# A change to a kernel

A Trainium2 kernel in raw Bass. Each change is traced through the code before it is run; then its result is given, and at the end why.

## The inputs

From the reference program:

~~~python
D_MODEL = 1024
BATCH = 1
SEQ = 256
DEPTH = 1
D_RNN = D_MODEL
RNN_BLOCKS = 16
RNN_BLOCK_W = D_RNN // RNN_BLOCKS
CONV_W = 4
LRU_C = 8.0
HEAD_DIM = 64
N_Q_HEADS = D_MODEL // HEAD_DIM
N_KV_HEADS = 4
GQA_GROUP = N_Q_HEADS // N_KV_HEADS
WINDOW = 128
ATTN_BLOCK = WINDOW
ROPE_THETA = 10000.0
Q_W = N_Q_HEADS * HEAD_DIM
KV_W = N_KV_HEADS * HEAD_DIM
D_FF = 4 * D_MODEL
PLE_DIM = 256
NORM_EPS = 1e-6
IN_WIDTHS = [D_RNN, D_RNN, Q_W, KV_W, KV_W, D_MODEL, D_MODEL]
IN_TOTAL = int(sum(IN_WIDTHS))
SPLIT_IDX = [int(v) for v in np.cumsum(IN_WIDTHS)[:-1]]
CHUNK = 64
Q_BLOCK = 128
MLA_HEADS = 8
Q_LORA = 384
KV_LORA = 256
NOPE_DIM = 64
ROPE_DIM = 32
V_DIM = 64
POOL_WIDTH = 512
POOL_WINDOWS = (2, 4, 8, 16)
N_POOL_GROUPS = len(POOL_WINDOWS)
POOL_GROUP_DIM = POOL_WIDTH // N_POOL_GROUPS
MEM_LEN = 256
MEM_HEADS = 4
MEM_HEAD_DIM = D_MODEL // MEM_HEADS
N_GROUPS = 4
EXPERTS_PER_GROUP = 8
N_EXPERTS = N_GROUPS * EXPERTS_PER_GROUP
EXPERT_FF = 256
TOP_K = 2
def setup_inputs(seed=0):
    out = dict(first_inputs(seed))
    for name, value in second_inputs(seed + 1).items():
        if name != "x":
            out[name + "_2"] = value
    return out
def setup_inputs(seed=0):
    import zlib
    import numpy as np
    out = dict(_drawn_inputs(seed))
    spreads = {}
    factors = {'g_mix': 4.034,
     'conv_b': 2.882,
     'b_rg': 8.0,
     'b_ig': 8.0,
     'q_gain': 5.504,
     'k_gain': 8.0,
     'sinks': 4.079,
     'g_ple': 8.0,
     'mix_norm_g_2': 6.359,
     'q_norm_g_2': 8.0,
     'kv_norm_g_2': 8.0,
     'xattn_norm_g_2': 8.0,
     'mem_norm_g_2': 8.0,
     'ffn_norm_g_2': 2.837,
     'b_router_group_2': 34.766,
     'b_router_expert_2': 12.628,
     'final_norm_g_2': 7.957}
    for name, (base, spread) in spreads.items():
        noise = np.random.default_rng([zlib.crc32(name.encode()), seed]).standard_normal(out[name].shape)
        drawn = base * np.exp(spread * noise) if base else spread * noise
        out[name] = __import__('jax').numpy.asarray(drawn.astype(out[name].dtype))
    for name, factor in factors.items():
        out[name] = (out[name] * factor).astype(out[name].dtype)
    return out
~~~

## The kernel

This version passes the check below. Parts that the changes do not touch are left out, as marked.

~~~python
from contextlib import ExitStack
import numpy as np
import concourse.bass as bass
from concourse import mybir
ALU = mybir.AluOpType
ACT = mybir.ActivationFunctionType
AXX = mybir.AxisListType.X
F = mybir.dt.float32
R = mybir.dt.float32r
I32 = mybir.dt.int32
S = 256
D = 1024
# ... lines 13 to 68 left out
    def mat(name, lead, k, cols, key=None):
        nk = k // 128
        for b, (c0, w) in enumerate(cols):
# ... lines 72 to 116 left out
TURNS = [("x", 8), ("mem", 8), ("m", 8), ("mlp", 8), ("p", 2), ("ple", 8), ("mix2", 8), ("q", 3), ("k", 2), ("m2", 8), ("xa", 8),
         ("ffn", 8)]
SQUARES = [("x", 2), ("mem", 2), ("w_out", 4), ("mlp", 4), ("ple", 4), ("q", 2), ("k", 2), ("w_mix_out_2", 4), ("w_xo_2", 4)]
# ... lines 120 to 137 left out
def build(nc, A, out):
    with ExitStack() as ctx:
        S = {k: ctx.enter_context(nc.semaphore(f"s_{k}")) for k in SEMAPHORES}
        PE, ACTE, DVE, POOL, SP = nc.tensor, nc.scalar, nc.vector, nc.gpsimd, nc.sync
# ... lines 142 to 159 left out
        BT = sb("BT", 2304)
        RA = sb("RA", 2080)
        RB = sb("RB", 2048)
        RC = sb("RC", 2048)
        RDK = sb("RDK", 2048)
        RD, KT = RDK[:, 0:1024], RDK[:, 1024:2048]
        TH, TL = [sbe("th0", 2048, R), 0], [sbe("tl0", 2048, R), 0]
        WH = [sbe(f"wh{i}", SLOT, R) for i in range(NW)]
        WL = [sbe(f"wl{i}", SLOT, R) for i in range(NW)]
        TH[1], TL[1] = sbe("th1", 2048, R), sbe("tl1", 2048, R)
# ... lines 170 to 172 left out
        PB = [ctx.enter_context(nc.psum_tensor(f"pb{i}", [128, 512], F)) for i in range(8)]
        def v3(t, a, n, off=0):
            return t[:, off:off + a * n].rearrange("p (a n) -> p a n", a=a)
        def cst(name, n=None, off=0):
            o = CAT[name] + off
            return CT[:, o:o + n]
# ... lines 179 to 190 left out
        U = {key: i for i, (key, _) in enumerate(units)}
# ... lines 192 to 214 left out
        def evicted(key, n=2):
# ... lines 216 to 219 left out
        TB_, SQ = starts(TURNS), starts(SQUARES)
# ... lines 221 to 236 left out
        W = [{"mx": small(8), "nm": small(8), "dn": small(8), "sk": small(8)} for i in range(2)]
# ... lines 238 to 277 left out
        def chunk(t, c, n=1):
            return t[:, 256 * c:256 * (c + n)]
# ... lines 280 to 283 left out
        SSV = {n: (S0[:, 0:1536], RC[:, 0:1536])[n % 2] for n in range(4)}
        SSV[4], SSV[5] = S0[:, 0:1536], BT[:, 512:2048]
        AREA = {n: [S0[:, 1536:1920], RC[:, 1536:1920], BT[:, 0:384], BT[:, 384:768]] if n < 4 else
                [KT[:, 0:384], KT[:, 384:768], S0[:, 1536:1920], BT[:, 0:384]] for n in range(6)}
        DST = {n: 0 if n < 4 else 4 for n in range(6)}
        def heads_of(n):
            return [4 * (n % 4) + i for i in range(4)]
        def att_lhs(n, h, t):
            if n >= 4:
                return S1[0:96, 256 * h + 128 * t:256 * h + 128 * t + 128]
            r, c = slice(64 * (h % 2), 64 * (h % 2) + 64), (h // 2) * 256 + t * 128
            return S1[r, c:c + 128]
        def att_rhs(n, h, a, b):
            if n >= 4:
                return RC[0:96, 256 * h + a:256 * h + b]
            r, c = slice(64 * (h % 2), 64 * (h % 2) + 64), (h // 4) * 256
            return KT[r, c + a:c + b]
        def att_val(n, h, t):
            return VM[:, t, h, :] if n >= 4 else KV[:, t, 256 + 64 * (h // 4):256 + 64 * (h // 4) + 64]
# ... lines 303 to 312 left out
        def load(i):
# ... lines 314 to 322 left out
            elif m >= 0 and slot(i) in ("ga", "gb", "bt"):
                SP.wait_ge(S["turn_mm"], TB_["m2"] + 8)
# ... lines 325 to 367 left out
        def sp_main():
            SP.dma_start(v3(X, 2, D), A["x"][0].rearrange("(t p) d -> p t d", p=128)).then_inc(S["d_x"], 16)
# ... lines 370 to 414 left out
        def pe_tokens(key, r, nu, which, k0, w, ready=None, at=(), first=None):
            banks = banks_of(key)
# ... lines 417 to 433 left out
        def pe_features(key, r, nu, which, ready=None, at=()):
            banks = banks_of(key)
# ... lines 436 to 474 left out
        def pe_turn(name, src, chunks, banks=(0, 1, 2, 3), step=1, ready=None, free=None):
            for c in chunks:
                b = banks[c % len(banks)]
                if ready is not None and c % 4 == 0:
                    PE.wait_ge(*ready(c))
                if c >= len(banks):
                    PE.wait_ge(S["turn_lo"], TB_[name] + c - len(banks) + 1)
                elif free is not None:
                    for f in free(b):
                        PE.wait_ge(*f)
                for t in range(2):
                    x = src[:, t, 128 * c:128 * c + 128] if step == 1 else src[:, t, c:128 * step:step]
                    m = PE.transpose(PB[b][:, 128 * t:128 * t + 128], x, ident)
                m.then_inc(S["turn_mm"], 1)
        def pe_row(rs, b):
            for t in range(2):
                m = PE.matmul(PB[b][:, 128 * t:128 * t + 128], rs[:, t:t + 1].to_broadcast([128, 128]), ident, start=True, stop=True,
                              skip_group_check=True)
            m.then_inc(S["row_mm"], 1)
        def pe_rnn_gates(c):
# ... lines 495 to 500 left out
            for j in range(2):
                m = PE.matmul(PB[b][:, 256 * j:256 * j + 256], BLOCKS[:, j, c, :], xc, start=True, stop=True, skip_group_check=True)
# ... lines 503 to 511 left out
        def pe_turn_q(j):
            b = 2 + j % 2
            PE.wait_ge(S["kq_T"], j + 1)
            for c in range(2):
                for t in range(2):
# ... lines 517 to 530 stand in the diff
                          skip_group_check=True).then_inc(S["sc_mm"], 1)
        def pe_turn_probs(n, two, scored=0):
            SS = SSV[n].rearrange("p (h n) -> p h n", h=4)
            if two == 0:
                PE.wait_ge(S["prob"], 2 * n + 2)
# ... lines 536 to 542 stand in the diff
                    PE.wait_ge(S["pt"], 4 * n + i - 1)
                for j in range(3):
                    m = PE.transpose(PB[b][:, 128 * j:128 * j + 128], SS[:, i, 128 * j:128 * j + 128], ident)
                m.then_inc(S["pt_mm"], 1)
        def pe_values(n):
            heads = list(zip(heads_of(n), AREA[n], (0, 0, 256, 256)))
            PE.wait_ge(S["pt"], 4 * n + 4)
            if n not in (0, 4):
                PE.wait_ge(S["o_lo"], 2 * n)
            def part(h, PT, c0, key, tokens, start, stop):
                rows, c = slice(64 * (h % 2), 64 * (h % 2) + 64), c0 + 128 * tokens
                return PE.matmul(PB[3][rows, c:c + 128], att_val(n, h, key), PT[:, 128 * (key + tokens):128 * (key + tokens) + 128],
                                 start=start, stop=stop, skip_group_check=True)
            for h, PT, c0 in heads:
                part(h, PT, c0, 0, 0, c0 == 0, True)
            for h, PT, c0 in heads:
                part(h, PT, c0, 0, 1, False, False)
            for h, PT, c0 in heads:
                part(h, PT, c0, 1, 1, False, True).then_inc(S["val_mm"], 1)
        def pe_down(b):
            for r in range(2):
                i = U["w_down", b, r]
                hi, lo, _ = pe_weights(i)
                if r == 0:
                    PE.wait_ge(S["hid_lo"], 2 * b + 2)
                if b == 0 and r == 0:
                    PE.wait_ge(S["turn_lo"], TB_["mlp"] + 8)
                for h in range(2):
                    for t in range(2):
                        for k in range(2):
                            kk = 4 * (b % 2) + 2 * r + k
                            c = slice(kk * 256 + t * 128, kk * 256 + t * 128 + 128)
                            m = pe_mm3(PB[2 * t + h][:, :], TH[1][:, c], TL[1][:, c], hi[:, k, 512 * h:512 * h + 512],
# ... lines 576 to 579 left out
        def pe_pool():
# ... lines 581 to 583 left out
            for g in range(4):
                PE.matmul(PB[2 + g // 2][:, 256 * (g % 2):256 * (g % 2) + 256], PW[:, g, :], UP[:, g, 16:272], start=(g % 2 == 0), stop=True,
                          skip_group_check=True).then_inc(S["pool_mm"], 1)
        def pe_turn2(q, src):
            if q == 0:
                PE.wait_ge(S["qrope2"], 2)
                PE.wait_ge(S["row"], 2)
                PE.wait_ge(S["turn_lo"], TB_["k"] + 2)
# ... lines 592 to 602 left out
        def pe_m_scores(h):
# ... lines 604 to 607 left out
            elif h == 0:
                PE.wait_ge(S["turn_lo"], TB_["xa"] + 8)
# ... lines 610 to 636 left out
        def pe_main():
# ... lines 638 to 654 left out
            for b in range(2):
# ... lines 656 to 660 left out
                if b == 0:
                    PE.wait_ge(S["d_rows"], 224)
                    PE.wait_ge(S["turn_lo"], TB_["x"] + 8)
# ... lines 664 to 677 left out
                        pe_rnn_gates(6 + r)
            for b in range(4):
                for r in range(2):
                    pe_tokens(("gates", b), r, 2, 0, 0, 512, None, {4: pe_turn_k} if (b, r) == (0, 1) else ())
# ... lines 682 to 705 stand in the diff
                    pe_tokens(("w_rnn_proj", b), r, 2, 1, 0, 512, (lambda kk: (S["y_lo"], kk // 2 + 1)) if b == 0 else None,
                              at_proj[b, r])
            for b in range(4):
                for r in range(2):
                    if b < 2:
                        pe_features(("w_xkv_2", b), r, 2, 0, turned("mem") if b == 0 else None, at_xkv[b, r])
                    else:
                        pe_tokens(("w_xkv_2", b), r, 2, 0, 0, 512, None, at_xkv[b, r])
            def turn_m(chunks):
                pe_turn("m", v3(GA, 2, 1024), chunks, ready=lambda c: (S["merged"], 2 if c < 4 else 4),
                        free=lambda b: [(S["pt"], 16), (S["o_lo"], 8)])
            def turn_x(name, before, chunks, free=None, **how):
                pe_turn(name, v3(X, 2, D), chunks, ready=lambda c: evicted((before, c // 4)), free=free, **how)
            for b in range(2):
                for r in range(2):
                    pe_tokens(("w_attn_proj", b), r, 2, 1, 0, 512, (lambda kk: (S["o_lo"], kk + 1)) if b == 0 else None,
                              {2: lambda: pe_values(3)} if (b, r) == (0, 0) else ())
                    if (b, r) == (1, 0):
                        turn_m(range(4))
            for b in range(2):
                for r in range(2):
                    pe_tokens(("w_out", b), r, 2, 0, 0, 512, turned("m") if b == 0 else None,
                              {4: lambda: turn_m(range(4, 8))} if (b, r) == (0, 0) else ())
                    if (b, r) == (1, 0):
                        turn_x("mlp", "w_out", range(4), free=lambda b: [(S["turn_lo"], TB_["m"] + 5 + b)])
# ... lines 731 to 741 left out
            def turn_ple(chunks):
                pe_turn("ple", v3(X, 2, D), chunks, banks=(0, 2, 1, 3), ready=lambda c: (S["mlp_x"], 2 if c < 4 else 4),
                        free=lambda b: [(S["mlp_x"], 2 if b % 2 == 0 else 4)])
# ... lines 745 to 747 left out
            def turn_mix2(chunks):
                pe_turn("mix2", v3(X, 2, D), chunks, ready=lambda c: (S["ple_x"], 2 if c < 4 else 4),
                        free=lambda b: [(S["turn_lo"], TB_["ple"] + 8)])
# ... lines 751 to 760 left out
            def row_mix2():
                PE.wait_ge(*scaled("mix2"))
                PE.wait_ge(S["turn_lo"], TB_["mix2"] + 8)
                pe_row(rs_of["mix2"], 0)
            def turn_q(c):
                if c == 0:
                    PE.wait_ge(*evicted(("lat", 0)))
                    PE.wait_ge(S["turn_lo"], TB_["mix2"] + 8)
                pe_turn("q", QL, (c,), banks=(2, 3))
            def turn_k(c):
                if c == 0:
                    PE.wait_ge(*evicted(("lat", 1)))
                pe_turn("k", kvn_src, (c,), banks=(2, 3), free=lambda b: [(S["turn_lo"], TB_["q"] + 3)])
            pe_features(("lat", 2), 0, 2, 0, None, {1: lambda: turn_q(0), 2: lambda: turn_q(1), 4: lambda: turn_q(2), 5: row_mix2})
            pe_features(("lat", 2), 1, 2, 0, None, {1: lambda: turn_k(0), 2: lambda: turn_k(1)})
            for b in range(2):
                pe_tokens(("w_q_up_2", b), 0, 1, 1, 0, 384, (lambda kk: (S["turn_lo"], TB_["q"] + kk + 1)) if b == 0 else None)
            for b in range(2):
# ... lines 779 to 790 stand in the diff
                        (3, 1): {1: lambda: pe_turn_probs(5, 1), 5: lambda: pe_values(5)}}
            for b in range(4):
                for r in range(2):
# ... lines 794 to 796 left out
            def turn_m2(chunks):
                pe_turn("m2", v3(GB, 2, 1024), chunks, ready=lambda c: (S["merged"], 6 if c < 4 else 8),
                        free=lambda b: [(S["pt"], 24), (S["o_lo"], 12)])
            pe_tokens(("w_attn_branch_2", 0), 0, 1, 1, 4, 512, lambda kk: (S["o_lo"], 8 + kk - 3))
            pe_tokens(("w_attn_branch_2", 1), 0, 1, 1, 4, 512, None, {5: lambda: turn_m2(range(4))})
            for b in range(2):
                for r in range(2):
                    pe_tokens(("w_mix_out_2", b), r, 2, 1, 0, 512, turned("m2") if b == 0 else None,
                              {4: lambda: turn_m2(range(4, 8))} if (b, r) == (0, 0) else ())
                    if (b, r) == (1, 0):
                        turn_x("xa", "w_mix_out_2", range(4), free=lambda b: [(S["turn_lo"], TB_["m2"] + 5 + b)])
# ... lines 808 to 856 left out
            PE.matmul(PB[1][:, 32:96].rearrange("p (a n) -> p a n", a=2), UO[:, 128:256], both_tiles, start=False, stop=False,
                      skip_group_check=True)
            PE.matmul(PB[1][:, 64:96], UO[:, 128:256], MK[:, 32:64], start=False, stop=True, skip_group_check=True).then_inc(S["rank_mm"], 1)
# ... lines 860 to 871 left out
        def act_turn(name, chunks, gain, which, scale=1.0, c0=0, banks=(0, 1, 2, 3), free=None):
            for c in chunks:
                b = banks[c % len(banks)]
                ACTE.wait_ge(S["turn_mm"], TB_[name] + c + 1)
# ... lines 876 to 892 left out
        def act_copy_pair(key, dst, func=ACT.Copy, scale=1.0):
# ... lines 894 to 905 left out
        def act_rnn_gates(c):
# ... lines 907 to 919 left out
            for dst, k in ((S1, sp4n), (S0, sp8n)):
                ACTE.activation(chunk(dst, c), T1, ACT.Exp, bias=k[:, c:c + 1], scale=k[:, c:c + 1]).then_inc(S["gate_a"], 1)
# ... lines 922 to 927 left out
        def act_gelu_square(j):
# ... lines 929 to 936 left out
            ACTE.activation(GT_[j % 2], chunk(RB, 2 * j, 2), ACT.Square, scale=float(np.sqrt(0.044715))).then_inc(S["gelu_sq"], 1)
# ... lines 938 to 940 left out
        def act_rnn_out(j):
            ACTE.wait_ge(S["rnn_y"], j + 1)
            ACTE.activation(chunk(TH[1], 2 * j, 2), chunk(RB, 2 * j, 2), ACT.Copy).then_inc(S["y_hi"], 1)
        def act_turn_k():
            for j in range(2):
# ... lines 946 to 948 left out
                ACTE.activation(KT[:, 512 * j:512 * j + 512], PB[2 + j][:, :], ACT.Copy).then_inc(S["kq_T"], 1)
        def act_turn_q():
            ACTE.wait_ge(S["scan"], 8)
            for j in range(4):
                ACTE.wait_ge(S["kq_mm"], j + 3)
                ACTE.activation(S1[:, 512 * j:512 * j + 512], PB[2 + j % 2][:, :], ACT.Copy).then_inc(S["kq_T"], 1)
        def act_exps(n, *two):
            SS, w = SSV[n].rearrange("p (h n) -> p h n", h=4), W[n % 2]
            ACTE.wait_ge(S["negmax"], n + 1)
            for i in [i for x in two for i in (2 * x, 2 * x + 1)]:
                h = heads_of(n)[i]
                for t in range(2):
                    sl = SS[:, i, 0:128] if t == 0 else SS[:, i, 128:384]
# ... lines 962 to 966 left out
            ACTE.activation(W[n % 2]["sk"], W[n % 2]["sk"], ACT.Exp).then_inc(S["sk_exp"], 1)
        def act_probs(n, two):
            for i in (2 * two, 2 * two + 1):
# ... lines 970 to 976 stand in the diff
                ACTE.wait_ge(*free)
            ACTE.activation(chunk(TH[1], DST[n] + heads_of(n)[0] // 2, 2), PB[3][:, :], ACT.Copy).then_inc(S["o_hi"], 2)
        def act_m_exps(h):
            E, mm, dd = S0[:, 512 * (h % 2):512 * (h % 2) + 512], mx4[:, 2 * h:2 * h + 2], dn4[:, 2 * h:2 * h + 2]
            ACTE.wait_ge(S["xmax"], h + 1)
            if h >= 2:
                ACTE.wait_ge(S["xt_mm"], h - 1)
            for t in range(2):
# ... lines 985 to 991 left out
        def act_m_values(h):
# ... lines 993 to 995 left out
            ACTE.activation(TH[1][:, 512 * h:512 * h + 512], PB[3][:, :], ACT.Copy).then_inc(S["xo_hi"], 1)
        def act_main():
# ... lines 998 to 1010 left out
            for c in (0, 2, 4, 6):
                ACTE.wait_ge(S["turn_mm"], c + 1)
                ACTE.activation(chunk(S1, c), PB[c % 4][:, 0:256], ACT.Copy, scale=col("g_mix", c)).then_inc(S["xt_a"], 1)
            for c in (4, 6, 0, 2):
                ACTE.wait_ge(S["xt_a"], c // 2 + 1)
                ACTE.wait_ge(S["xt_d"], c // 2 + 1)
                ACTE.activation(chunk(TH[0], c, 2), chunk(S1, c, 2), ACT.Copy).then_inc(S["turn_hi"], 2)
# ... lines 1018 to 1023 left out
            for b in range(2):
                for r in range(2):
                    act_unit("x", b, r)
                    if (b, r) == (0, 0):
                        ACTE.wait_ge(S["used"], 1)
                        ACTE.wait_ge(S["turn_lo"], TB_["x"] + 8)
                        ACTE.dma_start(v3(S1, 2, D), A["mem_2"][0].rearrange("(t p) d -> p t d", p=128)).then_inc(S["d_mem"], 16)
# ... lines 1031 to 1097 left out
            ACTE.dma_start(v3(RB, 2, D), A["mem_2"][0].rearrange("(t p) d -> p t d", p=128)).then_inc(S["d_mem"], 16)
# ... lines 1099 to 1102 left out
            for t in range(2):
                ACTE.activation(v3(RB, 2, D)[:, t, :], v3(RB, 2, D)[:, t, :], ACT.Copy, scale=mrs[:, t:t + 1]).then_inc(S["mem_scaled"], 1)
            act_turn("mem", range(4), "mem_norm_g_2", 0, banks=(2, 3), free=[(S["used"], U["gates", 3, 1] + 1)])
            act_unit("w_rnn_proj", 1, 0)
            act_turn("mem", range(4, 8), "mem_norm_g_2", 0, banks=(2, 3))
# ... lines 1108 to 1113 left out
                if b < 2:
                    act_copy_pair(("w_xkv_2", b), lambda h: RA[:, (4 * b + 2 * h) * 256:(4 * b + 2 * h) * 256 + 512])
                else:
                    act_copy_pair(("w_xkv_2", b), lambda t: MV[:, t, 512 * (b - 2):512 * (b - 2) + 512])
# ... lines 1118 to 1125 stand in the diff
                act_exps(n, 1)
                act_sink(n)
# ... lines 1128 to 1136 stand in the diff
                    act_unit("w_attn_proj", b, r)
                    if (b, r) == (0, 0):
                        act_values(3)
                    if (b, r) == (1, 0):
                        ACTE.wait_ge(S["merged"], 2)
                        act_turn("m", range(4), None, 0, scale=0.5, free=[(S["used"], U["w_xkv_2", 3, 1] + 1)])
            for b in range(2):
                for r in range(2):
# ... lines 1145 to 1153 left out
                    if (b, r) == (1, 0):
                        act_turn("mlp", range(4), "g_mlp", 0, free=[(S["used"], U["w_out", 1, 0] + 1)])
                        act_resid_squares("w_out", 0)
            for b in range(9):
                if b < 8:
# ... lines 1159 to 1166 left out
                    for h in range(2):
                        c0 = 4 * (b % 2) + 2 * h
# ... lines 1169 to 1173 left out
                        ACTE.activation(chunk(TH[1], c0, 2), s, ACT.Copy).then_inc(S["hid_hi"], 1)
# ... lines 1175 to 1182 left out
            for b in range(2):
                act_unit("w_ple_proj", b, 0)
                act_turn("ple", range(4 * b, 4 * b + 4), "g_ple", 0, banks=(0, 2, 1, 3),
                         free=[(S["used"], U["w_up", 7, 1] + 1)])
# ... lines 1187 to 1323 left out
            def act_ffn(chunks):
                for c in chunks:
                    ACTE.wait_ge(S["turn_mm"], TB_["ffn"] + c + 1)
                    ACTE.activation(chunk(S1, c), PB[c % 4][:, 0:256], ACT.Copy, scale=col("ffn_norm_g_2", c)).then_inc(S["turn_hi"], 1)
# ... lines 1328 to 1338 left out
            for i in range(2):
                ACTE.activation(UO[:, 128 * i:128 * i + 128], cst("upper", 128, 128 * i), ACT.Copy).then_inc(S["const_r"], 1)
# ... lines 1341 to 1347 left out
        def pool_main():
            POOL.memset(ROW[:, :], 0.0).then_inc(S["zero"], 1)
            POOL.memset(RB[:, :], 0.0).then_inc(S["blocks_0"], 1)
# ... lines 1351 to 1353 left out
            POOL.wait_ge(S["turn_lo"], TB_["mem"] + 8)
            POOL.memset(UP[:, :, 0:16], 0.0).then_inc(S["zt"], 1)
            POOL.wait_ge(S["used"], ROUTER)
            POOL.memset(SEL0[:, :].bitcast(F).rearrange("p (a n) -> p a n", n=64)[:, :, CAP:64], 0.0).then_inc(S["zero"], 1)
# ... lines 1358 to 1363 left out
        def dve_lo(i):
# ... lines 1365 to 1367 left out
            DVE.tensor_tensor(lo_of(i), raw_of(i), hi_of(i).bitcast(F), ALU.subtract).then_inc(S["lo"], 1)
# ... lines 1369 to 1428 left out
        def dve_turn(name, chunks, gain, which, scale=1.0, c0=0, banks=(0, 1, 2, 3)):
            for c in chunks:
                DVE.wait_ge(S["turn_hi"], TB_[name] + c + 1)
                DVE.scalar_tensor_tensor(chunk(TL[which], c0 + c), PB[banks[c % len(banks)]][:, 0:256], col(gain, c) if gain else scale,
                                         chunk(TH[which], c0 + c).bitcast(F), ALU.mult, ALU.subtract).then_inc(S["turn_lo"], 1)
# ... lines 1434 to 1452 left out
        def dve_gelu_in(j):
            DVE.wait_ge(S["gelu_sq"], j + 1)
            DVE.scalar_tensor_tensor(GT_[j % 2], GT_[j % 2], 1.0, chunk(RB, 2 * j, 2), ALU.add, ALU.mult).then_inc(S["gelu_q"], 1)
# ... lines 1456 to 1459 left out
        def dve_scan(j):
# ... lines 1461 to 1466 left out
            for c in (2 * j, 2 * j + 1):
                DVE.tensor_tensor_scan(XR[:, c, 0:256], chunk(S1, c), XR[:, c, 0:256], 0.0, ALU.mult, ALU.add).then_inc(S["scan"], 1)
# ... lines 1469 to 1473 left out
        def dve_rnn_lo(j):
            DVE.wait_ge(S["y_hi"], j + 1)
            DVE.tensor_tensor(chunk(TL[1], 2 * j, 2), chunk(RB, 2 * j, 2), chunk(TH[1], 2 * j, 2).bitcast(F),
                              ALU.subtract).then_inc(S["y_lo"], 1)
# ... lines 1478 to 1482 left out
        def dve_rope(n, *steps):
# ... lines 1484 to 1493 left out
            for i in steps:
                if i < 4:
                    tb = TB[:, f0 + i].unsqueeze(2).to_broadcast([128, 2, nh, 32])
                    DVE.tensor_tensor(tmp[i], h[(0, 1, 1, 0)[i]], tb, ALU.mult).then_inc(S["rope_d"], 1)
                else:
                    j = i - 4
                    DVE.wait_ge(S["rope_d"], 4 * n + 4)
# ... lines 1501 to 1516 stand in the diff
            DVE.wait_ge(S["sc_add"], 4 * n + 4)
            dve_then(DVE.tensor_reduce(mx[:, 0:4], SS[:, :, 0:128], AXX, ALU.max))
            dve_then(DVE.tensor_reduce(mx[:, 4:8], SS[:, :, 128:384], AXX, ALU.max))
# ... lines 1520 to 1532 left out
            DVE.tensor_tensor(nm3, m3, nsnk[:, h0:h0 + 4].unsqueeze(1).to_broadcast([128, 2, 4]), ALU.min).then_inc(S["negmax"], 1)
            DVE.wait_ge(S["negmax"], n + 1)
            DVE.tensor_tensor(sk3, nm3, snk[:, h0:h0 + 4].unsqueeze(1).to_broadcast([128, 2, 4]), ALU.add).then_inc(S["sk"], 1)
        def dve_probs(n):
            SS, w = SSV[n].rearrange("p (h n) -> p h n", h=4), W[n % 2]
# ... lines 1538 to 1544 left out
            dve_after()
            for t in range(2):
                sl = SS[:, :, 0:128] if t == 0 else SS[:, :, 128:384]
                DVE.tensor_tensor(sl, sl, dn[:, 4 * t:4 * t + 4].unsqueeze(2).to_broadcast([128, 4, 128 * (t + 1)]),
                                  ALU.mult).then_inc(S["prob"], 1)
        def dve_values(n):
            c = DST[n] + heads_of(n)[0] // 2
            DVE.wait_ge(S["o_hi"], 2 * n + 2)
            DVE.tensor_tensor(chunk(TL[1], c, 2), PB[3][:, :], chunk(TH[1], c, 2).bitcast(F), ALU.subtract).then_inc(S["o_lo"], 2)
        def dve_gated(key, r, b, g, into=None):
            DVE.wait_ge(S["used"], U[key, b, r] + 1)
            for t in range(2):
                o = half(g, t, b)
                DVE.scalar_tensor_tensor(o, o, 1.0, PB[banks_of((key, b))[t]][:, :], ALU.add, ALU.mult).then_inc(evicted((key, b))[0], 1)
                if into is not None:
                    i = half(into, t, b)
# ... lines 1561 to 1579 left out
        def dve_pool_means():
            sums_ = (WA[:, 0], WB[:, 0], WA[:, 2], WB[:, 2])
            dve_after()
            for g in range(4):
                dve_then(DVE.tensor_tensor(W16[:, g], sums_[g][:, 16:32], cst("count", 16, 16 * g), ALU.mult))
                DVE.scalar_tensor_tensor(UP[:, g, 32:272], sums_[g][:, 32:272], 1.0 / (2 << g), UP[:, g, 32:272], ALU.mult,
                                         ALU.subtract).then_inc(S["pooled"], 1)
            dve_after()
            for g in range(4):
                DVE.tensor_tensor(UP[:, g, 16:32], W16[:, g], UP[:, g, 16:32], ALU.subtract).then_inc(S["pooled"], 1)
# ... lines 1590 to 1622 left out
        def dve_rope2_q():
# ... lines 1624 to 1631 left out
            DVE.tensor_tensor(a_, m0, m1, ALU.subtract).then_inc(S["qrope2"], 1)
# ... lines 1633 to 1662 left out
        def dve_m_values(h):
            DVE.wait_ge(S["xo_hi"], h + 1)
            DVE.tensor_tensor(TL[1][:, 512 * h:512 * h + 512], PB[3][:, :], TH[1][:, 512 * h:512 * h + 512].bitcast(F),
                              ALU.subtract).then_inc(S["xo_lo"], 1)
# ... lines 1667 to 1692 left out
        def dve_route():
# ... lines 1694 to 1719 left out
            DVE.tensor_tensor(eg, G, b3(gm, 4), ALU.subtract).then_inc(S["route_e"], 1)
# ... lines 1721 to 1747 left out
            def low(t, r):
                DVE.wait_ge(S["xn_hi"], t + 1)
                hi, lo = [x[:, t, 2 * r:2 * r + 2] for x in XN4]
                DVE.scalar_tensor_tensor(lo, by_chunks[:, t, 2 * r:2 * r + 2], rs_of["ffn"][:, t:t + 1], hi.bitcast(F), ALU.mult,
                                         ALU.subtract).then_inc(S["xn_lo"], 1)
# ... lines 1753 to 1755 left out
            DVE.scalar_tensor_tensor(rank, PB[1][:, 0:64], 1.0, MK[:, :].bitcast(F), ALU.add, ALU.mult).then_inc(S["rank"], 1)
# ... lines 1757 to 1775 left out
            one, two = [o.rearrange("p t g n -> p t (g n)") for o in (o1, o2)]
# ... lines 1777 to 1783 left out
        def dve_main():
            DVE.wait_ge(S["d_first"], 32)
            for c in (1, 3, 5, 7):
                DVE.wait_ge(S["turn_mm"], c + 1)
                DVE.tensor_scalar(chunk(S1, c), PB[c % 4][:, 0:256], col("g_mix", c), None, ALU.mult).then_inc(S["xt_d"], 1)
            for n, c in enumerate((4, 6, 0, 2)):
                DVE.wait_ge(S["turn_hi"], 2 * n + 2)
                DVE.tensor_tensor(chunk(TL[0], c, 2), chunk(S1, c, 2), chunk(TH[0], c, 2).bitcast(F), ALU.subtract).then_inc(S["turn_lo"], 2)
            for h in range(2):
                DVE.wait_ge(S[("hi_half", "hi")[h]], 1)
                a = slice(256 * h, 256 * h + 256)
                DVE.tensor_tensor(v3(WL[1], 4, 512)[:, :, a], v3(RAW[1], 4, 512)[:, :, a], v3(WH[1], 4, 512)[:, :, a].bitcast(F),
                                  ALU.subtract).then_inc(S[("lo_half", "lo")[h]], 1)
# ... lines 1797 to 1853 left out
            DVE.wait_ge(S["square"], SQ["mem"] + 2)
# ... lines 1855 to 1917 left out
            dve_scan(3)
            dve_rnn_lo(2)
            dve_rnn_out(3)
# ... lines 1921 to 1949 stand in the diff
            for b in range(2):
                for r in range(2):
                    if (b, r) == (0, 0):
# ... lines 1953 to 1965 left out
            for b in range(9):
                if b < 8:
# ... lines 1968 to 1971 left out
                    if b == 1:
                        dve_scale("mlp", ssq["w_out"], D, rs_of["mlp"],
                                  lambda: DVE.tensor_tensor(mlp_rs2, rs_of["mlp"], rs_of["mlp"], ALU.mult))
                    for h in range(2):
                        c0 = 4 * (b % 2) + 2 * h
# ... lines 1977 to 1980 left out
                        DVE.tensor_tensor(chunk(TL[1], c0, 2), s, chunk(TH[1], c0, 2).bitcast(F), ALU.subtract).then_inc(S["hid_lo"], 1)
# ... lines 1982 to 2033 left out
            DVE.tensor_tensor(v3(rs_of["qk"], 2, 2), v3(rs_of["qk"], 2, 2), rs_of["mix2"].unsqueeze(1).to_broadcast([128, 2, 2]),
# ... lines 2035 to 2043 left out
            dve_unit("gates2", 0, 1)
            for level in (1, 2, 3):
                dve_pool_sum(level)
# ... lines 2047 to 2062 stand in the diff
            dve_unit("gates2", 2, 1)
            dve_probs(5)
            dve_values(4)
            dve_unit("gates2", 3, 0)
# ... lines 2067 to 2111 left out
            for c in (4, 6):
                DVE.wait_ge(S["turn_mm"], TB_["ffn"] + c + 1)
                DVE.tensor_scalar(chunk(S1, c), PB[c % 4][:, 0:256], col("ffn_norm_g_2", c), None, ALU.mult).then_inc(S["turn_lo"], 1)
# ... lines 2115 to 2124 left out
        def sparse(late):
# ... lines 2126 to 2148 left out
            def pe_choose(p):
# ... lines 2150 to 2161 left out
                for t in range(2):
                    c = 512 * t + 128 * (p % PS)
                    m = PE.matmul(b[:, 64 * t:64 * t + 256], SEL0[:, c:c + 128], IW[:, 192 * t:192 * t + 256], start=(t == 0), stop=(t == 1),
                                  skip_group_check=True)
# ... lines 2166 to 2376 left out
            def dve_split_weights():
# ... lines 2378 to 2381 left out
                DVE.tensor_tensor(w[:, :, 1], v3(cw, 2, 32), w[:, :, 0].bitcast(F), ALU.subtract).then_inc(S["weights"], 1)
# ... lines 2383 to 2477 left out
        def dense(late):
# ... lines 2479 to 2486 left out
            def pe_dense():
# ... lines 2488 to 2510 left out
                for kind, p in EXPERT_ORDER:
                    if kind == "in":
                        for r in range(4):
# ... lines 2514 to 2516 left out
                            for j in range(2):
                                b = 4 + 2 * j + r // 2
                                for c in range(2):
                                    for k in range(4):
                                        x = slice((4 * (r % 2) + k) * 256, (4 * (r % 2) + k) * 256 + 256)
                                        m = PE.matmul(PB[b][:, 256 * c:256 * c + 256],
                                                      w[:, j, k, 128 * c:128 * c + 128], XT[:, x],
                                                      start=(r % 2 == 0 and k == 0 and c == 0), stop=(r % 2 == 1 and k == 3),
                                                      skip_group_check=True)
# ... lines 2526 to 2529 left out
                    else:
                        for k in range(2):
# ... lines 2532 to 2536 left out
                            for bank in range(4):
                                t, h = bank // 2, bank % 2
                                for j in range(2):
                                    kk = 2 * ((2 * p + j) % 4) + k
                                    c = slice(kk * 256 + t * 128, kk * 256 + t * 128 + 128)
                                    m = PE.matmul(PB[bank][:, :], HH[:, c], w[:, j, 512 * h:512 * h + 512],
                                                  start=(p == 0 and j == 0 and k == 0), stop=(p == NP - 1 and j == 1 and k == 1),
                                                  skip_group_check=True)
# ... lines 2545 to 2648 left out
~~~

## The check

Each version is built for the chip and then run in the instruction-level simulator with its race detector on. The run must end, and the outputs must be finite and agree with the reference within bounds. A version can fail by a data race, a semaphore race, a deadlock, NaN or inf, wrong values, a read of memory that it has not written, or a refusal by the build. The simulator fills memory that was never written with NaN and refuses most reads of bytes that still belong to an earlier tile.

## Change 1, to the kernel above

~~~diff
--- before.py
+++ after.py
@@ -517,14 +517,30 @@
                     m = PE.transpose(PB[b][:, c * 256 + t * 128:c * 256 + t * 128 + 128],
                                      QK[:, t, (2 * j + c) * 128:(2 * j + c) * 128 + 128], ident)
             m.then_inc(S["kq_mm"], 1)
-        def pe_scores(n, two):
+        def pe_scores(n):
+            if n == 0:
+                PE.wait_ge(S["kq_T"], 6)
+            else:
+                PE.wait_ge(S["sc_add"], 4 * n)
+            if n == 1:
+                PE.wait_ge(S["turn_lo"], TB_["mem"] + 8)
+            if n >= 2:
+                PE.wait_ge(S["pt"], 4 * (n - 1))
+                PE.wait_ge(S["o_lo"], 2 * (n - 1))
+            for t in (1, 0):
+                w = 128 * (t + 1)
+                for i, h in enumerate(heads_of(n)):
+                    c = w * (i // 2)
+                    m = PE.matmul(PB[i % 2 + 2 * (1 - t)][:, c:c + w], att_lhs(n, h, t), att_rhs(n, h, 0, w), start=True, stop=True,
+                                  skip_group_check=True)
+                    if i >= 2:
+                        m.then_inc(S["sc_mm"], 1)
+        def pe_scores2(n, two):
             for i in (2 * two, 2 * two + 1):
                 h, b = heads_of(n)[i], i % 2
                 if i >= 2:
                     PE.wait_ge(S["sc_add"], 4 * n + i - 1)
-                elif n not in (0, 4):
-                    if i == 0 and n not in (1, 5):
-                        PE.wait_ge(S["pt"], 4 * (n - 2) + 4)
+                elif n == 5:
                     PE.wait_ge(S["sc_add"], 4 * (n - 1) + 3 + i)
                 PE.matmul(PB[b][:, 0:128], att_lhs(n, h, 0), att_rhs(n, h, 0, 128), start=True, stop=True, skip_group_check=True)
                 PE.matmul(PB[b][:, 128:384], att_lhs(n, h, 1), att_rhs(n, h, 0, 256), start=False, stop=True,
@@ -536,7 +552,7 @@
             if scored:
                 PE.wait_ge(S["sc_add"], scored)
             for i in (2 * two, 2 * two + 1):
-                b = (2, 0)[i % 2]
+                b = i % 2
                 if i == 0 and n not in (0, 4):
                     PE.wait_ge(S["pt"], 4 * n - 1)
                 if i >= 2:
@@ -682,24 +698,21 @@
             def turn_mem(*chunks):
                 if chunks[0] == 0:
                     PE.wait_ge(S["mem_scaled"], 2)
-                pe_turn("mem", v3(RB, 2, D), chunks, banks=(2, 3), free=lambda b: [(S["kq_T"], 6)])
-            def scores_0():
-                PE.wait_ge(S["kq_T"], 6)
-                pe_scores(0, 0)
+                pe_turn("mem", v3(RB, 2, D), chunks, banks=(2, 3), free=lambda b: [(S["sc_add"], 4)])
             def values_0():
                 PE.wait_ge(S["turn_lo"], TB_["mem"] + 8)
                 pe_turn_probs(0, 0, 8)
             at_proj = {(0, 0): {4 + j: (lambda j=j: pe_turn_q(j)) for j in range(4)},
-                       (0, 1): {1: scores_0, 5: lambda: pe_scores(0, 1)},
+                       (0, 1): {2: lambda: pe_scores(0)},
                        (1, 0): {e: (lambda c=c: turn_mem(c)) for c, e in enumerate((1, 2, 4, 5))},
                        (1, 1): {e: (lambda c=c: turn_mem(4 + c)) for c, e in enumerate((1, 2, 4, 5))}}
-            at_xkv = {(0, 0): {0: lambda: pe_scores(1, 0), 4: lambda: pe_scores(1, 1)},
-                      (0, 1): {1: values_0, 5: lambda: pe_turn_probs(0, 1)},
-                      (1, 0): {1: lambda: pe_values(0), 2: lambda: pe_scores(2, 0), 5: lambda: pe_scores(2, 1)},
-                      (1, 1): {1: lambda: pe_turn_probs(1, 0, 12), 5: lambda: pe_turn_probs(1, 1)},
-                      (2, 0): {0: lambda: pe_values(1), 2: lambda: pe_scores(3, 0), 5: lambda: pe_scores(3, 1)},
-                      (2, 1): {1: lambda: pe_turn_probs(2, 0, 16), 5: lambda: pe_turn_probs(2, 1)},
-                      (3, 0): {0: lambda: pe_values(2)},
+            at_xkv = {(0, 0): {4: lambda: pe_scores(1)},
+                      (0, 1): {3: values_0, 6: lambda: pe_turn_probs(0, 1)},
+                      (1, 0): {1: lambda: pe_values(0), 5: lambda: pe_scores(2)},
+                      (1, 1): {3: lambda: pe_turn_probs(1, 0, 12), 6: lambda: pe_turn_probs(1, 1)},
+                      (2, 0): {1: lambda: pe_values(1), 5: lambda: pe_scores(3)},
+                      (2, 1): {3: lambda: pe_turn_probs(2, 0, 16), 6: lambda: pe_turn_probs(2, 1)},
+                      (3, 0): {1: lambda: pe_values(2)},
                       (3, 1): {2: lambda: pe_turn_probs(3, 0), 6: lambda: pe_turn_probs(3, 1)}}
             for b in range(2):
                 for r in range(2):
@@ -779,12 +792,12 @@
                 pe_tokens(("w_kv_up_2", b), 0, 1, 1, 4, 512, (lambda kk: (S["turn_lo"], TB_["k"] + kk - 3)) if b == 0 else None)
             def scores_4():
                 PE.wait_ge(S["t2"], 8)
-                pe_scores(4, 0)
+                pe_scores2(4, 0)
             at_gates = {(0, 0): {6: lambda: pe_turn2(0, lambda t, h: QM[:, t, 96 * h:96 * h + 96])},
                         (0, 1): {5: lambda: pe_turn2(1, lambda t, h: KC[:, t, h, :])},
                         (1, 0): {4: scores_4},
-                        (1, 1): {0: lambda: pe_scores(4, 1), 3: pe_pool, 5: lambda: pe_scores(5, 0)},
-                        (2, 0): {1: lambda: pe_scores(5, 1)},
+                        (1, 1): {0: lambda: pe_scores2(4, 1), 3: pe_pool, 5: lambda: pe_scores2(5, 0)},
+                        (2, 0): {1: lambda: pe_scores2(5, 1)},
                         (2, 1): {4: lambda: (PE.wait_ge(S["pool_lo"], 4), pe_turn_probs(4, 0, 24)),
                                  6: lambda: pe_turn_probs(4, 1)},
                         (3, 0): {1: lambda: pe_values(4), 5: lambda: pe_turn_probs(5, 0)},
@@ -970,7 +983,7 @@
                 ACTE.wait_ge(S["pt_mm"], 4 * n + i + 1)
                 if n not in (0, 4):
                     ACTE.wait_ge(S["val_mm"], 4 * n)
-                ACTE.activation(AREA[n][i], PB[(2, 0)[i % 2]][:, 0:384], ACT.Copy).then_inc(S["pt"], 1)
+                ACTE.activation(AREA[n][i], PB[i % 2][:, 0:384], ACT.Copy).then_inc(S["pt"], 1)
         def act_values(n, free=None):
             ACTE.wait_ge(S["val_mm"], 4 * n + 4)
             if free is not None:
@@ -1118,8 +1131,8 @@
             act_unit("w_xkv_2", 0, 0)
             act_probs(0, 0)
             act_unit("w_xkv_2", 0, 1)
+            act_probs(0, 1)
             act_exps(1, 0)
-            act_probs(0, 1)
             for n in (1, 2, 3):
                 act_xkv(n - 1)
                 act_unit("w_xkv_2", n, 0)
@@ -1128,9 +1141,9 @@
                 act_values(n - 1, (S["used"], U["w_rnn_proj", 1, 1] + 1) if n == 1 else None)
                 act_probs(n, 0)
                 act_unit("w_xkv_2", n, 1)
+                act_probs(n, 1)
                 if n < 3:
                     act_exps(n + 1, 0)
-                act_probs(n, 1)
             act_xkv(3)
             for b in range(2):
                 for r in range(2):
@@ -1501,16 +1514,21 @@
                     outs = [h[j]] if n < 2 else [KD.rearrange("p t (h c n) -> p t h c n", h=4, c=2)[:, :, :, c, 32 * j:32 * j + 32] for c in range(2)]
                     for o in outs:
                         DVE.tensor_tensor(o, tmp[2 * j], tmp[2 * j + 1], (ALU.subtract, ALU.add)[j]).then_inc(S["rope"], 1)
-        def dve_masked(n, two):
+        def dve_masked(n):
             SS = SSV[n].rearrange("p (h n) -> p h n", h=4)
-            if n in (2, 3) and two == 0:
+            if n in (2, 3):
                 DVE.wait_ge(S["pt_mm"], 4 * (n - 2) + 4)
+            for b, (i, w, o) in enumerate(((0, 256, 128), (1, 256, 128), (0, 128, 0), (1, 128, 0))):
+                DVE.wait_ge(S["sc_mm"], 4 * n + b + 1)
+                DVE.tensor_tensor(SS[:, i::2, o:o + w], v3(PB[b], 2, w), cst("mask1", w, o).unsqueeze(1).to_broadcast([128, 2, w]),
+                                  ALU.add).then_inc(S["sc_add"], 1)
+        def dve_masked2(n, two):
+            SS = SSV[n].rearrange("p (h n) -> p h n", h=4)
             if n == 4 and two == 0:
                 DVE.wait_ge(S["t2"], 8)
             for i in (2 * two, 2 * two + 1):
                 DVE.wait_ge(S["sc_mm"], 4 * n + i + 1)
-                DVE.tensor_tensor(SS[:, i], PB[i % 2][:, 0:384], cst("mask1" if n < 4 else "mask2", 384),
-                                  ALU.add).then_inc(S["sc_add"], 1)
+                DVE.tensor_tensor(SS[:, i], PB[i % 2][:, 0:384], cst("mask2", 384), ALU.add).then_inc(S["sc_add"], 1)
         def dve_max(n):
             SS, w = SSV[n].rearrange("p (h n) -> p h n", h=4), W[n % 2]
             mx, nm, h0 = w["mx"], w["nm"], heads_of(n)[0]
@@ -1921,29 +1939,25 @@
             dve_unit("gates", 3, 1)
             dve_rnn_lo(3)
             dve_unit("w_rnn_proj", 0, 0)
-            dve_masked(0, 0)
+            dve_masked(0)
             dve_unit("w_rnn_proj", 0, 1)
-            dve_masked(0, 1)
             dve_max(0)
             dve_turn("mem", range(4), "mem_norm_g_2", 0, banks=(2, 3))
             dve_gated("w_rnn_proj", 1, 0, GA)
             dve_unit("w_rnn_proj", 1, 0)
             dve_turn("mem", range(4, 8), "mem_norm_g_2", 0, banks=(2, 3))
-            dve_masked(1, 0)
             dve_unit("w_rnn_proj", 1, 1)
-            dve_masked(1, 1)
+            dve_masked(1)
             dve_probs(0)
             dve_max(1)
             dve_unit("w_xkv_2", 0, 0)
             dve_gated("w_rnn_proj", 1, 1, GA)
             dve_unit("w_xkv_2", 0, 1)
             for n in (1, 2, 3):
-                if n < 3:
-                    dve_masked(n + 1, 0)
                 dve_probs(n)
                 dve_values(n - 1)
                 if n < 3:
-                    dve_masked(n + 1, 1)
+                    dve_masked(n + 1)
                     dve_max(n + 1)
                 dve_unit("w_xkv_2", n, 0)
                 dve_unit("w_xkv_2", n, 1)
@@ -2047,16 +2061,16 @@
             dve_pool_means()
             dve_unit("gates2", 1, 0)
             DVE.wait_ge(S["t2"], 8)
-            dve_masked(4, 0)
-            dve_masked(4, 1)
+            dve_masked2(4, 0)
+            dve_masked2(4, 1)
             dve_unit("gates2", 1, 1)
             dve_max(4)
             for g in range(4):
                 DVE.wait_ge(S["pool_hi"], g // 2 * 2 + 2)
                 DVE.scalar_tensor_tensor(chunk(TL[1], g), PB[2 + g // 2][:, 256 * (g % 2):256 * (g % 2) + 256], col("pool_scale_2", g),
                                          chunk(TH[1], g).bitcast(F), ALU.mult, ALU.subtract).then_inc(S["pool_lo"], 1)
-            dve_masked(5, 0)
-            dve_masked(5, 1)
+            dve_masked2(5, 0)
+            dve_masked2(5, 1)
             dve_max(5)
             dve_unit("gates2", 2, 0)
             dve_probs(4)
~~~

### Trace

1. The hunks, in order.
 - `pe_scores(n)` now emits a whole head group: t=1 into banks 0/1, t=0 into banks 2/3, with `sc_mm` increments for i>=2. The old form lives on as `pe_scores2` for n=4,5.
 - `pe_turn_probs` uses banks 0/1 instead of 2/0.
 - `turn_mem` has its `free` changed from `kq_T` 6 to `sc_add` 4, and the event tables `at_proj` and `at_xkv` are re-timed.
 - `at_gates` is a rename only.
 - `act_probs` reads `PB[i % 2]`.
 - ACT order: `act_exps(n + 1, 0)` moves behind `act_probs(n, 1)`.
 - `dve_masked(n)` reads four banks. `dve_masked2` serves n=4,5.
 - DVE order: one masked call per n, placed after `dve_values(n-1)` for n+1 = 2 and 3.

2. Layout of the scores. For t=1, w=256 and c=256*(i//2): head 0 lands in bank 0 columns 0:256, head 1 in bank 1 0:256, head 2 in bank 0 256:512, head 3 in bank 1 256:512. For t=0, w=128: banks 2 and 3, columns 0:128 and 128:256. Each output stays within 512 fp32. DVE reads b=0 as `v3(PB[0], 2, 256)` into `SS[:, 0::2, 128:384]`, which is heads 0 and 2. Then b=1 gives heads 1 and 3, while b=2,3 give `SS[:, i::2, 0:128]`. The old layout also had t=1 at 128:384 and t=0 at 0:128. The mask slice is `cst("mask1", w, o)` with the same offset o. Shapes are [128,2,w] on all three operands, with one PSUM input, so the instruction is legal and the values match.

3. Does a second `start=True` in one bank spoil the first head? The Trainium skill's PSUM page says `first_mm` clears bits over the bank, not data. Neither group accumulates later, so the first head's data stays.

4. Could two row tiles write one bank together? The lhs rows are `64 * (h % 2)` and h%2 equals i%2, because heads start at a multiple of 4. Bank 0 and bank 2 see only rows 0:64, banks 1 and 3 only rows 64:128. The PSUM page's warning about different row tiles in one bank is therefore not met inside a group. Neighbours in these banks on PE are separated by semaphore waits (step 6).

5. Counts. `sc_mm` rises at i=2 and 3 for each t: four per n, in bank order 0,1,2,3. DVE waits 4n+1 to 4n+4 in the same order. TensorE matmuls complete in program order, so the increment of the second head covers the first. `sc_add` also gets four per n. After n=3 it is 16, so `pe_scores2(5, 0)` waiting 19 and 20 and `pe_turn_probs(4, 0, 24)` keep their meaning. `dve_max(n)` waits 4n+4, which is all four adds.

6. Banks over time.
 - scores(0): `kq_T` 6 = 2 K copies + 4 Q copies, so banks 2/3 have been read. Banks 0/1 were entered under that same wait before.
 - mem turns in banks 2/3: `sc_add` 4 means DVE has read both. The later ones wait on `turn_lo`.
 - scores(1): `sc_add` 4 frees 0/1, `turn_lo` mem+8 frees 2/3.
 - probs(0): `sc_add` 8 frees 0/1. i=2 waits pt 1, i=3 waits pt 2, matching reuse of bank 0 and then bank 1.
 - values(0) in bank 3: scores(1) there is covered by that same `sc_add` 8, since PE already passed it.
 - scores(2): `sc_add` 8, pt 4 and o_lo 2 cover bank 2, banks 0/1 and bank 3.
 - values(1): bank 3 held scores(2), covered by `sc_add` 12 in probs(1).
 - scores(3): `sc_add` 12, pt 8, o_lo 4. probs(2) waits 16.

7. Probs(3) has `scored=0`. At i=0 it waits pt 11, which covers bank 0. Bank 1 at i=1 was last written by probs(2) i=3, which needs pt 12. Is that missing? `pe_values(2)` sits at (3,0) and waits `4 * n + 4` = 12 before it, so PE has already observed 12. For probs(5), `pe_values(4)` waits pt 20 first. After each pass, `turn_m` waits pt 16 and o_lo 8, and `turn_m2` waits pt 24 and o_lo 12.

8. The newly used bank 1 for probs(4): the last writers are scores(5) i=1,3, both read by `sc_add` 24. Bank 2 is now left to the pool, which is only looser.

9. SBUF reuse. masked(2) overwrites S0: `pt_mm` 4 precedes it. masked(3) overwrites RC: `pt_mm` 8. masked(1) writes RC later than before. The AREA copies still wait `val_mm` 4n.

10. Cycles, first trip. DVE reaches masked(0) after `dve_unit("w_rnn_proj", 0, 0)`. PE issues scores(0) at (0,1) event 2 and needs at most the y_lo made by `dve_rnn_lo(3)`, earlier on DVE. masked(1) sits where the old masked(1,1) sat, and PE's event 4 of xkv (0,0) now needs only older things: `sc_add` 4 and mem turn_lo. probs(0) on PE needs prob 2 and `sc_add` 8, both ahead on DVE. ACT's probs(0,1) needs `pt_mm` 4, then exps(1,0) needs negmax 2, which DVE reaches without exps(1).

11. Middle trip. PE at xkv (1,0) event 5 waits o_lo 2. That needs DVE probs(1), then ACT exps(1,1), `act_sink(1)` and values(0). Before these ACT runs `act_xkv(0)` (evicting finished units) and `act_unit("w_xkv_2", 1, 0)`. val_mm 4 comes from event 1 of the same unit, so it is already issued. Old scores(2,1) needed only DVE's early masked(2,0), so this is a new dependence. If `act_unit` waited for unit (1,0) itself to be used, a cycle would close. The body of `act_unit` is left out. What is printed: ACT waits `used` 1 explicitly after `act_unit("x", 0, 0)`, and `act_turn("mlp", ...)` waits `used` of w_out (1,0) right after `act_unit` of it. Both would be redundant if `act_unit(i)` waited for unit i, so a looser slot wait is likelier.

12. Last trips. scores(3) at (2,0) event 5 waits o_lo 4 and pt 8. ACT gives pt 8 in trip 1, and values(1) after `act_unit(2,0)`, exps(2,1). exps(2) needs negmax 3, from masked(2) and max(2) on DVE, already possible at (1,0) event 5. probs(1) on PE needs prob 4, which precedes masked(2). n=3 adds no masked call. The same shape as step 11, with no other loop seen.

13. Weighing. Layout, counts, bank handovers and buffer reuse close on printed waits. The riskiest new access is scores(n) writing bank 3 after values(n-2), closed by `PE.wait_ge(S["o_lo"], 2 * (n - 1))`. That same wait carries the only residual danger, a hang through the unseen `act_unit`. The forecast is a pass, with deadlock as the alternative.

Verdict before the run: it passes the check (chance of passing: 80 in 100).

### Result

The version passed the check. It also gave the right result on a Trainium2 chip.

## Why change 1 passed

A near version failed with a data race:

~~~text
PsumBankConflict: PSUM bank conflict (core 0): Activation READ(pb2) and the earlier PE WRITE(pb2) both use PSUM bank 2, partitions 0-31, and nothing orders them: the earlier instruction is PE instruction #1023 and engine Activation is only synchronized with PE instructions through #1016.
Prior Instruction I-1484 :  PE Matmult out=[dt.float32@pb2_set+128:[[512, 128], [1, 128]]] in=[dt.float32@RDK_set+1536:[[2048, 64], [1, 128]], dt.float32@S1_set+1280:[[2048, 64], [1, 128]]] start_tensor_calc=True stop_tensor_calc=True tile_size=(64, 128) tile_position=(0, 0)  update:S[s_sc_mm]++1
[cut]
~~~

From that version to this one (the hunks that bear on the fault; 2 others are left out):

~~~diff
--- before.py
+++ after.py
@@ -527,4 +527,5 @@
             if n >= 2:
                 PE.wait_ge(S["pt"], 4 * (n - 1))
+                PE.wait_ge(S["o_lo"], 2 * (n - 1))
             for t in (1, 0):
                 w = 128 * (t + 1)
@@ -561,18 +562,18 @@
                 m.then_inc(S["pt_mm"], 1)
         def pe_values(n):
-            heads = list(zip(heads_of(n), AREA[n], (2, 2, 3, 3)))
+            heads = list(zip(heads_of(n), AREA[n], (0, 0, 256, 256)))
             PE.wait_ge(S["pt"], 4 * n + 4)
             if n not in (0, 4):
                 PE.wait_ge(S["o_lo"], 2 * n)
-            def part(h, PT, b, key, tokens, start, stop):
-                rows, c = slice(64 * (h % 2), 64 * (h % 2) + 64), 256 + 128 * tokens
-                return PE.matmul(PB[b][rows, c:c + 128], att_val(n, h, key), PT[:, 128 * (key + tokens):128 * (key + tokens) + 128],
+            def part(h, PT, c0, key, tokens, start, stop):
+                rows, c = slice(64 * (h % 2), 64 * (h % 2) + 64), c0 + 128 * tokens
+                return PE.matmul(PB[3][rows, c:c + 128], att_val(n, h, key), PT[:, 128 * (key + tokens):128 * (key + tokens) + 128],
                                  start=start, stop=stop, skip_group_check=True)
-            for h, PT, b in heads:
-                part(h, PT, b, 0, 0, True, True)
-            for h, PT, b in heads:
-                part(h, PT, b, 0, 1, False, False)
-            for h, PT, b in heads:
-                part(h, PT, b, 1, 1, False, True).then_inc(S["val_mm"], 1)
+            for h, PT, c0 in heads:
+                part(h, PT, c0, 0, 0, c0 == 0, True)
+            for h, PT, c0 in heads:
+                part(h, PT, c0, 0, 1, False, False)
+            for h, PT, c0 in heads:
+                part(h, PT, c0, 1, 1, False, True).then_inc(S["val_mm"], 1)
         def pe_down(b):
             for r in range(2):
@@ -706,11 +707,11 @@
                        (1, 0): {e: (lambda c=c: turn_mem(c)) for c, e in enumerate((1, 2, 4, 5))},
                        (1, 1): {e: (lambda c=c: turn_mem(4 + c)) for c, e in enumerate((1, 2, 4, 5))}}
-            at_xkv = {(0, 0): {2: lambda: pe_scores(1)},
-                      (0, 1): {1: values_0, 5: lambda: pe_turn_probs(0, 1)},
-                      (1, 0): {2: lambda: (pe_values(0), pe_scores(2))},
-                      (1, 1): {1: lambda: pe_turn_probs(1, 0, 12), 5: lambda: pe_turn_probs(1, 1)},
-                      (2, 0): {2: lambda: (pe_values(1), pe_scores(3))},
-                      (2, 1): {1: lambda: pe_turn_probs(2, 0, 16), 5: lambda: pe_turn_probs(2, 1)},
-                      (3, 0): {0: lambda: pe_values(2)},
+            at_xkv = {(0, 0): {4: lambda: pe_scores(1)},
+                      (0, 1): {3: values_0, 6: lambda: pe_turn_probs(0, 1)},
+                      (1, 0): {1: lambda: pe_values(0), 5: lambda: pe_scores(2)},
+                      (1, 1): {3: lambda: pe_turn_probs(1, 0, 12), 6: lambda: pe_turn_probs(1, 1)},
+                      (2, 0): {1: lambda: pe_values(1), 5: lambda: pe_scores(3)},
+                      (2, 1): {3: lambda: pe_turn_probs(2, 0, 16), 6: lambda: pe_turn_probs(2, 1)},
+                      (3, 0): {1: lambda: pe_values(2)},
                       (3, 1): {2: lambda: pe_turn_probs(3, 0), 6: lambda: pe_turn_probs(3, 1)}}
             for b in range(2):
@@ -988,6 +989,5 @@
             if free is not None:
                 ACTE.wait_ge(*free)
-            for two in range(2):
-                ACTE.activation(chunk(TH[1], DST[n] + heads_of(n)[0] // 2 + two), PB[2 + two][:, 256:512], ACT.Copy).then_inc(S["o_hi"], 1)
+            ACTE.activation(chunk(TH[1], DST[n] + heads_of(n)[0] // 2, 2), PB[3][:, :], ACT.Copy).then_inc(S["o_hi"], 2)
         def act_m_exps(h):
             E, mm, dd = S0[:, 512 * (h % 2):512 * (h % 2) + 512], mx4[:, 2 * h:2 * h + 2], dn4[:, 2 * h:2 * h + 2]
@@ -1568,8 +1568,6 @@
         def dve_values(n):
             c = DST[n] + heads_of(n)[0] // 2
-            for two in range(2):
-                DVE.wait_ge(S["o_hi"], 2 * n + two + 1)
-                DVE.tensor_tensor(chunk(TL[1], c + two), PB[2 + two][:, 256:512], chunk(TH[1], c + two).bitcast(F),
-                                  ALU.subtract).then_inc(S["o_lo"], 1)
+            DVE.wait_ge(S["o_hi"], 2 * n + 2)
+            DVE.tensor_tensor(chunk(TL[1], c, 2), PB[3][:, :], chunk(TH[1], c, 2).bitcast(F), ALU.subtract).then_inc(S["o_lo"], 2)
         def dve_gated(key, r, b, g, into=None):
             DVE.wait_ge(S["used"], U[key, b, r] + 1)
~~~

The easiest place to break is bank handover into `pe_scores(n)` for n = 2 and 3. It now writes banks 2 and 3, and bank 3 still holds the result of `pe_values(n-2)`, which ACT copies and DVE subtracts. `PE.wait_ge(S["o_lo"], 2 * (n - 1))` closes this: for n=2 it asks for 2, which `dve_values(0)` supplies only after `o_hi` 2 and its own PSUM read.

The near version lacked that wait. The message's operands, RDK+1536 and S1+1280, decode to head 10, t=0, so I-1484 is the third head of `pe_scores(2)`, writing columns 128:256 of bank 2. There `pe_values(0)` put results in banks 2 and 3, and `(pe_values(0), pe_scores(2))` ran back to back with only `pt` 4 and `sc_add` 8 before the scores. The unnamed ACT read is likely `act_values(0)` on `PB[2 + two][:, 256:512]`. The columns are disjoint, yet the PSUM page sets the hazard by bank and quadrant, and the message agrees.

The passing version also moves values to bank 3 alone, so `act_values` no longer touches bank 2. Without the `o_lo` wait the same conflict would likely move to bank 3 (not run).

The trace in hindsight. The forecast was right. Step 6 decided it, with the bank list and `o_lo` 2 for scores(2), 4 for scores(3); step 13 named the same wait as the riskiest closing line, and the near run confirms that choice. Step 11 rested on a guess about the omitted body of `act_unit`, and its "right after `act_unit` of it" for w_out leans on left-out lines as well. The result settles that doubt: waiting `o_lo` 2 inside xkv unit (1,0) closes no cycle. Step 12, which took over the same shape for `o_lo` 4, is settled with it.

To carry over. When PE work is moved into a PSUM bank that another product used, list every reader of the old contents on ACT and DVE and find the PE wait that covers the last one, counting by whole bank and quadrant even where columns are disjoint. Then check that the engine giving that wait can reach it without the new work.
